# A change to a kernel

A Trainium2 kernel in Tile. Each change is traced through the code before it is run; then its result is given, and at the end why.

## The inputs

From the reference program:

~~~python
D_MODEL = 1024
BATCH = 1
SEQ = 256
DEPTH = 2
CHUNK = 64
N_MIXERS = 2
N_CONV_LAYERS = (DEPTH + 1) // 2
N_RET_LAYERS = DEPTH // 2
CONV_WIDTH = 31
RET_HEADS = 4
RET_QK_DIM = D_MODEL
RET_V_DIM = 2 * D_MODEL
RET_HEAD_QK = RET_QK_DIM // RET_HEADS
RET_HEAD_V = RET_V_DIM // RET_HEADS
ROPE_BASE = 10000.0
N_GROUPS = 4
EXPERTS_PER_GROUP = 8
N_EXPERTS = N_GROUPS * EXPERTS_PER_GROUP
TOP_K_IN_GROUP = 2
EXPERT_FF = D_MODEL // 2
DEEPNORM_ALPHA = (2.0 * DEPTH) ** 0.25
DEEPNORM_BETA = (8.0 * DEPTH) ** -0.25
LN_EPS = 1e-5
kernel_name = "hybrid_conv_retention_hmoe_deepnorm"
_drawn_inputs = setup_inputs
def setup_inputs(seed: int = 0) -> dict:
    key = jax.random.key(seed)
    ks = jax.random.split(key, 26)
    D, F = D_MODEL, EXPERT_FF
    nrm = jax.random.normal
    f32 = jnp.float32
    x = nrm(ks[0], (BATCH, SEQ, D), f32)
    offset = jax.random.randint(ks[1], (BATCH, 1), 0, 4096, dtype=jnp.int32)
    positions = (offset + jnp.arange(SEQ, dtype=jnp.int32)[None, :]).astype(jnp.int32)
    Lc, Lr = N_CONV_LAYERS, N_RET_LAYERS
    return {
        "x": x,
        "positions": positions,
        "conv_w_pw1": nrm(ks[2], (Lc, D, 2 * D), f32) * D ** -0.5,
        "conv_b_pw1": nrm(ks[3], (Lc, 2 * D), f32) * 0.02,
        "conv_w_dw": nrm(ks[4], (Lc, CONV_WIDTH, D), f32) * CONV_WIDTH ** -0.5,
        "conv_b_dw": nrm(ks[5], (Lc, D), f32) * 0.02,
        "conv_ln_g": 1.0 + 0.05 * nrm(ks[6], (Lc, D), f32),
        "conv_ln_b": nrm(ks[7], (Lc, D), f32) * 0.02,
        "conv_w_pw2": nrm(ks[8], (Lc, D, D), f32) * D ** -0.5 * DEEPNORM_BETA,
        "conv_b_pw2": nrm(ks[9], (Lc, D), f32) * 0.02,
        "ret_w_qkvg": nrm(ks[10], (Lr, D, 2 * RET_QK_DIM + 2 * RET_V_DIM), f32) * D ** -0.5,
        "ret_gn_g": 1.0 + 0.05 * nrm(ks[11], (Lr, RET_V_DIM), f32),
        "ret_gn_b": nrm(ks[12], (Lr, RET_V_DIM), f32) * 0.02,
        "ret_w_o": nrm(ks[13], (Lr, RET_V_DIM, D), f32) * RET_V_DIM ** -0.5 * DEEPNORM_BETA,
        "ln1_g": 1.0 + 0.05 * nrm(ks[14], (DEPTH, D), f32),
        "ln1_b": nrm(ks[15], (DEPTH, D), f32) * 0.02,
        "ln2_g": 1.0 + 0.05 * nrm(ks[16], (DEPTH, D), f32),
        "ln2_b": nrm(ks[17], (DEPTH, D), f32) * 0.02,
        "moe_w_grp": nrm(ks[18], (DEPTH, D, N_GROUPS), f32) * D ** -0.5,
        "moe_b_grp": nrm(ks[19], (DEPTH, N_GROUPS), f32) * 0.01,
        "moe_w_route": nrm(ks[20], (DEPTH, D, N_EXPERTS), f32) * D ** -0.5,
        "moe_b_route": nrm(ks[21], (DEPTH, N_EXPERTS), f32) * 0.01,
        "moe_w_gate": nrm(ks[22], (DEPTH, N_EXPERTS, D, F), f32) * D ** -0.5,
        "moe_w_up": nrm(ks[23], (DEPTH, N_EXPERTS, D, F), f32) * D ** -0.5,
        "moe_w_down": nrm(ks[24], (DEPTH, N_EXPERTS, F, D), f32) * F ** -0.5 * DEEPNORM_BETA,
    }
def setup_inputs(seed=0):
    import zlib
    import numpy as np
    out = dict(_drawn_inputs(seed))
    spreads = {}
    factors = {'conv_b_pw1': 5.773,
     'conv_b_dw': 4.317,
     'conv_ln_g': 3.234,
     'conv_ln_b': 6.319,
     'conv_b_pw2': 3.246,
     'ret_gn_g': 4.44,
     'ret_gn_b': 8.0,
     'moe_b_grp': 8.0,
     'moe_b_route': 6.7}
    for name, (base, spread) in spreads.items():
        noise = np.random.default_rng([zlib.crc32(name.encode()), seed]).standard_normal(out[name].shape)
        drawn = base * np.exp(spread * noise) if base else spread * noise
        out[name] = __import__('jax').numpy.asarray(drawn.astype(out[name].dtype))
    for name, factor in factors.items():
        out[name] = (out[name] * factor).astype(out[name].dtype)
    return out
~~~

## The kernel

This version passes the check below. Parts that the changes do not touch are left out, as marked.

~~~python
import math
from collections import deque
from contextlib import ExitStack
import concourse.bass as bass
import concourse.tile as tile
from concourse import mybir
from concourse.masks import make_identity
from concourse._compat import with_exitstack
F32 = mybir.dt.float32
F32R = mybir.dt.float32r
BF = mybir.dt.bfloat16
I32 = mybir.dt.int32
AF = mybir.ActivationFunctionType
OP = mybir.AluOpType
AX = mybir.AxisListType
P = 128
D = 1024
T = 256
KT = 8
DEPTH = 2
NE = 32
FF = 512
CAP = 64
CW = 31
NH = 4
VD = 2048
ALPHA = (2.0 * DEPTH) ** 0.25
EPS = 1e-5
RING = 10
YB = 2
NPOOL, NPE = 10, 3
NCC = 261
DKN = 384
class Weights:
    def __init__(self, nc, ringp, splitp, pieces):
        self.nc, self.ringp, self.splitp, self.pieces = nc, ringp, splitp, pieces
        self.loaded = 0
        self.tiles, self.parts = {}, {}
        self.order = [i for i, (_, sp) in enumerate(pieces) if sp]
        self.nsplit = 0
        self.at = 0
    def load(self, n=1):
        for _ in range(n):
            if self.loaded == len(self.pieces):
                return
            src = self.pieces[self.loaded][0]
            t = self.ringp.tile([P, 2048], F32, tag="ring", name=f"w{self.loaded}")
            v = t.rearrange("p (a b) -> p a b", a=src.shape[1])
            self.nc.sync.dma_start(v, src)
            self.tiles[self.loaded] = v
            self.loaded += 1
    def ahead(self, n):
        done = sum(1 for i in self.order[:self.nsplit] if i >= self.at)
        while done < n and self.nsplit < len(self.order) and self.order[self.nsplit] < self.loaded:
            i = self.order[self.nsplit]
            w = self.tiles.pop(i)
            hi = self.splitp.tile([P, 2048], F32R, tag="hi", name=f"h{i}").rearrange("p (a b) -> p a b", a=w.shape[1])
            lo = self.splitp.tile([P, 2048], F32R, tag="lo", name=f"l{i}").rearrange("p (a b) -> p a b", a=w.shape[1])
            self.nc.scalar.activation(hi, w, AF.Copy)
            self.nc.vector.tensor_tensor(lo, w, hi.bitcast(F32), op=OP.subtract)
            self.parts[i] = (hi, lo)
            self.nsplit += 1
            done += 1
            self.load()
    def take(self):
        i = self.at
        if self.pieces[i][1]:
            if i not in self.parts:
                self.ahead(1)
            self.at += 1
            self.ahead(1)
            return self.parts.pop(i)
        self.at += 1
        return self.tiles.pop(i)
def col_pieces(w, cols, rows, split):
    v = w.rearrange("(k p) f -> p k f", p=P)
    return [(v[:, 4 * r:4 * r + 4, 512 * c:512 * c + 512], split) for c, r in zip(cols, rows)]
@with_exitstack
def trunk(ctx, tc, a, out):
    nc = tc.nc
    ET = mybir.EngineType
    V, S, G, PE = nc.vector, nc.scalar, nc.gpsimd, nc.tensor
    ctx.enter_context(tc.manual_schedule(engines={ET.PE, ET.Activation, ET.DVE, ET.Pool}))
    consts = ctx.enter_context(tc.tile_pool(name="consts", bufs=1))
    ringp = ctx.enter_context(tc.tile_pool(name="ring", bufs=RING))
    splitp = ctx.enter_context(tc.tile_pool(name="split", bufs=2))
    small = ctx.enter_context(tc.tile_pool(name="small", bufs=2))
    handp = ctx.enter_context(tc.tile_pool(name="hand", bufs=4))
    psum = ctx.enter_context(tc.tile_pool(name="psum", bufs=2, space=bass.MemoryType.PSUM))
    def acc1(name):
        return psum.tile([P, 512], F32, tag="acc", name=name, bufs=4)
    def hand(name, dt):
        return handp.tile([P, 4, T], dt, tag="hd", name=name)
    def sm1(name, dt=F32):
        return psum.tile([P, 512], dt, tag="sm", name=name, bufs=4)
    pieces = []
    pw1 = a["conv_w_pw1"][0].rearrange("(k p) f -> p k f", p=P)
    for j in range(4):
        for g in (1, 0):
            pieces.append((pw1[:, :, g * D + j * 256:g * D + j * 256 + 256], False))
    pieces += col_pieces(a["conv_w_pw2"][0], [0, 1, 0, 1], [0, 0, 1, 1], True)
    def moe_pieces(L):
        wg = a["moe_w_gate"][L].rearrange("e (p k) f -> e p k f", k=KT)
        wu = a["moe_w_up"][L].rearrange("e (p k) f -> e p k f", k=KT)
        wd = a["moe_w_down"][L].rearrange("e (p k) f -> e p k f", k=4)
        o = []
        for e in range(NE + 1):
            if e < NE:
                for j in range(2):
                    o.append((wg[e, :, 4 * j:4 * j + 4, :], True))
                    o.append((wu[e, :, 4 * j:4 * j + 4, :], True))
            if e:
                for j in range(2):
                    o.append((wd[e - 1, :, 2 * j:2 * j + 2, :], False))
        return o
    pieces += moe_pieces(0)
    pieces += col_pieces(a["ret_w_qkvg"][0], [c for c in range(12) for _ in range(2)], [0, 1] * 12, True)
    pieces += col_pieces(a["ret_w_o"][0], [0, 1] * 4, [0, 0, 1, 1, 2, 2, 3, 3], True)
    pieces += moe_pieces(1)
    W = Weights(nc, ringp, splitp, pieces)
    cur = consts.tile([P, 2, D], F32, name="cur")
    cstk = ExitStack()
    cp = cstk.enter_context(tc.tile_pool(name="conv", bufs=1))
    pt = cp.tile([P, KT, 36], F32, name="pt")
    S.dma_start(pt, a["conv_par"])
    xT = cp.tile([P, KT, T], F32, tag="xTt", name="xT")
# ... lines 127 to 131 left out
    cc = consts.tile([P, NCC], F32, name="cc")
    nc.sync.dma_start(cc, a["cc"])
    wrt = consts.tile([P, DEPTH, KT, 36], F32, name="wrt")
    nc.sync.dma_start(wrt, a["router_w"])
    brt = consts.tile([36, DEPTH], F32, name="brt")
    nc.sync.dma_start(brt, a["router_b"])
    iota = cc[:, 0:256]
    slot = cc[:, 256:257]
    invf = cc[:, 257:258]
    W.load(RING - 4)
    ident = consts.tile([P, P], F32, name="ident")
    make_identity(nc, ident)
    identb = consts.tile([P, P], BF, name="identb")
    G.tensor_copy(identb, ident)
    onesb = consts.tile([P, P], BF, name="onesb")
    G.memset(onesb, 1.0)
    onesf = consts.tile([P, P], F32, name="onesf")
    G.memset(onesf, 1.0)
    epsc = consts.tile([P, 1], F32, name="epsc")
    G.memset(epsc, EPS)
    hpi = consts.tile([P, 1], F32, name="hpi")
    G.memset(hpi, math.pi / 2)
    triub = consts.tile([P, P], BF, name="triub")
    cosT = consts.tile([P, T], F32, name="cosT")
    sinT = consts.tile([P, T], F32, name="sinT")
    def row_bcast(src, n):
        return bass.AP(tensor=src.tensor, offset=src.offset, ap=[[0, P], [1, n]])
    def load_ln(pool, which, L, tag="ln"):
        t = pool.tile([P, 2, D], F32, tag=tag, name=f"{which}{L}")
        nc.sync.dma_start(t[:, 0], row_bcast(a[which + "_g"][L], D))
        nc.sync.dma_start(t[:, 1], row_bcast(a[which + "_b"][L], D))
        return t[:, 0], t[:, 1]
    def layer_norm(tt, halves, g, b, name):
        st = small.tile([P, 2, 6], F32, tag="bst", name=name + "st")
        for n in range(2):
            V.bn_stats(st[:, n], halves[n])
        mv = small.tile([P, 2], F32, tag="mv", name=name + "mv")
        V.bn_aggr(mv, st)
        std = small.tile([P, 1], F32, tag="std", name=name + "sd")
# ... lines 171 to 174 left out
        r = small.tile([P, 1], F32, tag="rst", name=name + "r")
        V.reciprocal(r, std)
        V.scalar_tensor_tensor(cur[:, tt], cur[:, tt], r, b, op0=OP.mult, op1=OP.add)
    def transposes(tt, evac, perm=False):
        v = cur[:, tt].rearrange("t (p k) -> t k p", k=KT) if perm else cur[:, tt].rearrange("t (k p) -> t k p", p=P)
        for q in range(2):
            ps = sm1(f"tr{tt}{q}").rearrange("p (a b) -> p a b", a=4)
            for k in range(4):
                PE.transpose(ps[:, k], v[:, q * 4 + k], ident)
            evac(ps, tt, q)
    def rotary_tables(rp):
        if True:
            big = rp.tile([P, 2, D], F32, tag="ln", name="rot")
            big = big.rearrange("p a (b t) -> p (a b) t", t=T)
            pi = big[:, 0:2].rearrange("p a t -> p (a t)").bitcast(I32).rearrange("p (t two) -> p t two", two=2)
            src = a["positions"][0]
            nc.gpsimd.dma_start(pi, bass.AP(tensor=src.tensor, offset=src.offset, ap=[[0, P], [1, T]]).bitcast(I32).rearrange("p (t two) -> p t two", two=2))
            ang = big[:, 2]
            nc.gpsimd.tensor_copy(ang, pi[:, :, 0])
            nc.gpsimd.tensor_scalar(ang, ang, invf, None, op0=OP.mult)
            two_pi = 2.0 * math.pi
            import numpy as np
            def top(v, bits):
                m, ex = math.frexp(v)
                return math.ldexp(math.floor(m * 2.0 ** bits) / 2.0 ** bits, ex)
            c1 = top(two_pi, 12)
            c2 = top(two_pi - c1, 12)
            c3 = top(two_pi - c1 - c2, 12)
            c4 = float(np.float32(two_pi - c1 - c2 - c3))
            mag = 1.5 * 2.0 ** 23
            k = big[:, 3]
            tmp = big[:, 4]
            def rnd(o, i, m):
                nc.gpsimd.tensor_scalar(o, i, m, None, op0=OP.add)
                nc.gpsimd.tensor_scalar(o, o, m, None, op0=OP.subtract)
            def sub(part, c):
                nc.gpsimd.tensor_scalar(tmp, part, c, None, op0=OP.mult)
                nc.gpsimd.tensor_tensor(ang, ang, tmp, op=OP.subtract)
            nc.gpsimd.tensor_scalar(k, ang, 1.0 / two_pi, None, op0=OP.mult)
            rnd(k, k, mag)
            ka = big[:, 5]
            kb = big[:, 6]
            rnd(ka, k, mag * 2.0 ** 20)
            nc.gpsimd.tensor_tensor(k, k, ka, op=OP.subtract)
            rnd(kb, k, mag * 2.0 ** 10)
            nc.gpsimd.tensor_tensor(k, k, kb, op=OP.subtract)
            for part, c in ((ka, c1), (kb, c1), (ka, c2), (k, c1), (kb, c2), (ka, c3), (k, c2), (kb, c3),
                            (ka, c4), (k, c3), (kb, c4)):
                sub(part, c)
            nc.gpsimd.tensor_scalar(k, ang, 1.0 / two_pi, None, op0=OP.mult)
            rnd(k, k, mag)
            for c in (c1, c2, c3):
                sub(k, c)
            lim = 3.1415925
            nc.gpsimd.tensor_scalar(ang, ang, lim, -lim, op0=OP.min, op1=OP.max)
            def finish():
                nc.scalar.activation(sinT, ang, AF.Sin)
                nc.scalar.activation(tmp, ang, AF.Abs)
                nc.scalar.activation(cosT, tmp, AF.Sin, bias=hpi, scale=-1.0)
            return finish
    mark = {}
    def conv(front):
        bp2 = cp.tile([P, D], F32, name="bp2")
        nc.sync.dma_start(bp2, row_bcast(a["conv_b_pw2"][0], D))
        lg, lb = load_ln(cp, "ln1", 0)
        h = cp.tile([P, KT, T + CW - 1], F32, name="h")
        G.memset(h[:, :, 0:CW - 1], 0.0)
        cv = cp.tile([P, KT, T], F32, name="cv")
        shift = cp.tile([P, T], F32, name="shift")
        taps = list(range(CW))
        t_pe, t_po, t_dv = taps[:NPE], taps[NPE:NPE + NPOOL], taps[NPE + NPOOL:]
        dgs, sums, gps, ws = {}, {}, {}, {}
        stat = sm1("stat")
        def tap(c, k):
            return h[:, c, k:k + T], pt[:, c, k:k + 1]
        def diags(c):
            dgs[c] = cp.tile([P, NPE, P], F32, tag="dg", name=f"dg{c}", bufs=2)
            for i, k in enumerate(t_pe):
                S.activation(dgs[c][:, i], ident, AF.Copy, scale=pt[:, c, k:k + 1])
        def pointwise(c):
            j, ci = divmod(c, 2)
            if ci == 0:
                ws[j] = (W.take(), W.take())
            ps = sm1(f"pw1_{c}").rearrange("p (a b) -> p a b", a=2)
            for gi, w in ((1, ws[j][0]), (0, ws[j][1])):
                for kt in range(KT):
                    PE.matmul(ps[:, gi], w[:, kt, ci * P:(ci + 1) * P], xT[:, kt], start=kt == 0, stop=kt == KT - 1)
            if ci == 1:
                W.load(2)
            sg = cp.tile([P, T], F32, tag="sg", name=f"sg{c}", bufs=2)
            S.activation(sg, ps[:, 1], AF.Sigmoid, bias=pt[:, c, 35:36])
            V.scalar_tensor_tensor(h[:, c, CW - 1:], ps[:, 0], pt[:, c, 34:35], sg, op0=OP.add, op1=OP.mult)
        def side_taps(c):
            t = [cp.tile([P, T], F32, tag="gp", name=f"gp{c}", bufs=2)]
            for i, k in enumerate(t_po):
                src, wk = tap(c, k)
                if i:
                    t.append(cp.tile([P, T], F32, tag="gt", name=f"gt{c}_{k}", bufs=3))
                S.activation(t[-1], src, AF.Copy, scale=wk)
                if i:
                    G.tensor_tensor(t[0], t[0], t[-1], op=OP.add)
            gps[c] = t[0]
            sums[c] = (acc1(f"dwa{c}"), acc1(f"dwb{c}"))
            for i, k in enumerate(t_pe):
                PE.matmul(sums[c][0][:, :T], dgs[c][:, i], tap(c, k)[0], start=i == 0, stop=i == NPE - 1)
        def main_taps(c):
            for i, k in enumerate(t_dv):
                src, wk = tap(c, k)
                o = sums[c][1 - i % 2][:, :T]
                if i == 0:
                    V.tensor_scalar(o, src, wk, pt[:, c, 31:32], op0=OP.mult, op1=OP.add)
                else:
                    V.scalar_tensor_tensor(o, src, wk, o, op0=OP.mult, op1=OP.add)
        def merge(c):
            V.tensor_tensor(cv[:, c], sums[c][1][:, :T], gps[c], op=OP.add)
            V.tensor_tensor(cv[:, c], sums[c][0][:, :T], cv[:, c], op=OP.add)
            if c == 0:
                ps = sm1("shiftp")
                PE.matmul(ps[:, :T], onesf, cv[:, 0], start=True, stop=True)
                S.activation(shift, ps[:, :T], AF.Copy, scale=1.0 / P)
                V.tensor_tensor(cv[:, 0], cv[:, 0], shift, op=OP.subtract)
            sq = cp.tile([P, T], F32, tag="sq", name=f"sq{c}", bufs=2)
            S.activation(sq, cv[:, c], AF.Square)
            for tt in range(2):
                for i, src in enumerate((cv[:, c], sq)):
                    at = tt * 2 + i
                    PE.matmul(stat[:, at:at + 1], src[:, tt * P:(tt + 1) * P], onesf[:, 0:1],
                              start=c == 0 and at == 0, stop=c == KT - 1, skip_group_check=True)
        for c in range(KT + 2):
            if c < KT:
                diags(c)
                pointwise(c)
            if 1 <= c <= KT:
                if c > 1:
                    merge(c - 2)
                    G.tensor_tensor(gps[c - 1], gps[c - 1], shift, op=OP.subtract)
                main_taps(c - 1)
            if c < KT:
                side_taps(c)
            if c == 3:
                for tt in range(2):
                    S.activation(cur[:, tt], cur[:, tt], AF.Copy, scale=ALPHA)
                    G.tensor_tensor(cur[:, tt], cur[:, tt], bp2, op=OP.add)
            if c == 2:
                V.tensor_scalar(triub, iota[:, 0:P], cc[:, 258:259], None, op0=OP.is_gt)
        W.ahead(2)
        merge(KT - 1)
        accs = [[acc1(f"pw2_{tt}{n}") for n in range(2)] for tt in range(2)]
        for tt in range(2):
            for n in range(2):
                PE.matmul(accs[tt][n], ident, cur[:, tt, n * 512:(n + 1) * 512], start=True, stop=False)
        st = small.tile([P, 2, 2], F32, tag="cst", name="cst")
        S.activation(st, stat[:, 0:4].rearrange("p (a b) -> p a b", a=2), AF.Copy, scale=1.0 / D)
        var = small.tile([P, 2, 2], F32, tag="cst", name="cvar")
        V.tensor_tensor(var[:, :, 0], st[:, :, 0], st[:, :, 0], op=OP.mult)
        V.tensor_tensor(var[:, :, 1], st[:, :, 1], var[:, :, 0], op=OP.subtract)
        S.activation(var[:, :, 1], var[:, :, 1], AF.Sqrt, bias=epsc)
        V.reciprocal(st[:, :, 1], var[:, :, 1])
        V.tensor_tensor(st[:, :, 0], st[:, :, 0], st[:, :, 1], op=OP.mult)
        dg = cp.tile([P, 2, 2, P], F32, name="dgs")
        rows = sm1("rows").rearrange("p (i t) -> p i t", i=2)
        for i in (1, 0):
            for tt in range(2):
                V.tensor_scalar(dg[:, i, tt], ident, st[:, tt, i:i + 1], None, op0=OP.mult)
                PE.matmul(rows[:, i, tt * P:(tt + 1) * P], onesf, dg[:, i, tt], start=True, stop=True)
        sh = cp.tile([P, KT, T], F32R, tag="xTt", name="sh")
        sl = cp.tile([P, KT, T], F32R, name="sl")
        for q in range(4):
            s = slice(q * 2, q * 2 + 2)
            for i, op in ((1, OP.mult), (0, OP.subtract)):
                V.tensor_tensor(cv[:, s], cv[:, s], rows[:, None, i].to_broadcast([P, 2, T]), op=op)
            for c in (2 * q, 2 * q + 1):
                S.activation(cv[:, c], cv[:, c], AF.Silu, bias=pt[:, c, 33:34], scale=pt[:, c, 32:33])
            if q:
                parts(cv, sh, sl, q - 1)
        parts(cv, sh, sl, 3)
        project(lambda kt: sh[:, kt], lambda kt: sl[:, kt], 2, accs)
        for tt in range(2):
            layer_norm(tt, accs[tt], lg, lb, f"lnc{tt}")
            front(tt)
        cstk.close()
    def parts(cv, sh, sl, q):
        s = slice(q * 2, q * 2 + 2)
        V.tensor_copy(sh[:, s], cv[:, s])
        V.tensor_tensor(sl[:, s], cv[:, s], sh[:, s].bitcast(F32), op=OP.subtract)
    def project(sh, sl, nk, accs, before=None):
        for kq in range(nk):
            if before:
                before(kq)
            for n in range(2):
                hi, lo = W.take()
                for tt in range(2):
                    ts = slice(tt * P, (tt + 1) * P)
                    o = accs[tt][n]
                    for k in range(4):
                        kt = kq * 4 + k
                        l = kt == nk * 4 - 1
                        PE.matmul(o, sh(kt)[:, ts], hi[:, k], start=False, stop=False)
                        PE.matmul(o, sh(kt)[:, ts], lo[:, k], start=False, stop=False)
                        PE.matmul(o, sl(kt)[:, ts], hi[:, k], start=False, stop=l)
    def ret_front():
        x = [[hand(f"x{p}{q}", F32R) for q in range(2)] for p in "hl"]
        def evac(ps, tt, q):
            ts = slice(tt * P, (tt + 1) * P)
            S.activation(x[0][q][:, :, ts], ps, AF.Copy)
            V.tensor_tensor(x[1][q][:, :, ts], ps, x[0][q][:, :, ts].bitcast(F32), op=OP.subtract)
        def front(tt):
            transposes(tt, evac)
        mark["x"] = x
        return front
    def retention(front):
        x = mark["x"]
        def xh(kt):
            return x[0][kt // 4][:, kt % 4]
        def xl(kt):
            return x[1][kt // 4][:, kt % 4]
        with tc.tile_pool(name="ret", bufs=1) as rp:
            for tt in range(2):
                G.tensor_scalar(cur[:, tt], cur[:, tt], ALPHA, None, op0=OP.mult)
            qk = rp.tile([P, 2, KT, T], F32, tag="yb", name="qk")
            vv = rp.tile([P, 2, VD], F32, tag="vv", name="vv")
            gg = rp.tile([P, 2, VD], F32, name="gg")
            dms = {}
            def qk_chunk(c):
# ... lines 399 to 410 left out
                for i in range(2):
                    v, o = ps[i], qk[:, c // 2, (c % 2) * 4 + 2 * i:(c % 2) * 4 + 2 * i + 2]
                    t1 = rp.tile([P, 2, T], F32, tag="on", bufs=2, name=f"ro{c}{i}")
# ... lines 414 to 417 left out
            def vg_half(ps, half):
                hi, lo = W.take()
                for k in range(4):
                    kt = half * 4 + k
                    for tt in range(2):
                        ts = slice(tt * P, (tt + 1) * P)
                        PE.matmul(ps[tt], xh(kt)[:, ts], hi[:, k], start=kt == 0, stop=False)
                        PE.matmul(ps[tt], xh(kt)[:, ts], lo[:, k], start=False, stop=False)
                        PE.matmul(ps[tt], xl(kt)[:, ts], hi[:, k], start=False, stop=kt == KT - 1)
            def vg_evac(ps, c, dst):
                cs = slice((c % 4) * 512, (c % 4) * 512 + 512)
                for tt in range(2):
                    S.activation(dst[:, tt, cs], ps[tt], AF.Silu if c >= 8 else AF.Copy)
            def scores(h):
                dm = rp.tile([P, DKN], F32, tag="dm", name=f"dm{h}", bufs=2)
                nc.sync.dma_start(dm, a["decay"][h])
                p = rp.tile([P, DKN], F32, tag="pT", name=f"pT{h}", bufs=2)
# ... lines 435 to 443 left out
            def attend(h, p):
                hs = slice(h * 512, (h + 1) * 512)
                on = []
                for it in range(2):
# ... lines 448 to 451 left out
                    st = small.tile([P, 6], F32, tag="ost", name=f"ost{h}{it}")
                    V.bn_stats(st, po)
                    mv = small.tile([P, 2], F32, tag="mv", name=f"omv{h}{it}")
                    V.bn_aggr(mv, st)
                    std = small.tile([P, 1], F32, tag="std", name=f"osd{h}{it}")
                    S.activation(std, mv[:, 1:2], AF.Sqrt, bias=epsc)
                    r = small.tile([P, 1], F32, tag="rst", name=f"or{h}{it}")
                    V.reciprocal(r, std)
                    o = rp.tile([P, 512], F32, tag="on", name=f"on{h}{it}", bufs=2)
# ... lines 461 to 463 left out
            def finish(h, on):
                hs = slice(h * 512, (h + 1) * 512)
                gng = rp.tile([P, 512], F32, tag="gng", name=f"gng{h}", bufs=1)
                gnb = rp.tile([P, 512], F32, tag="gnb", name=f"gnb{h}", bufs=1)
                nc.sync.dma_start(gng, row_bcast(a["ret_gn_g"][0, hs], 512))
                nc.sync.dma_start(gnb, row_bcast(a["ret_gn_b"][0, hs], 512))
                for tt in range(2):
                    y = on[tt]
                    V.tensor_tensor(y, y, gng, op=OP.mult)
                    V.tensor_tensor(y, y, gnb, op=OP.add)
                    V.tensor_tensor(gg[:, tt, hs], y, gg[:, tt, hs], op=OP.mult)
# ... lines 475 to 493 left out
            yl = rp.tile([P, 2 * KT, T], F32R, tag="yb", name="yl")
            def y_tiles(h):
                for tt in range(2):
                    ps = sm1(f"yt{h}{tt}").rearrange("p (a b) -> p a b", a=4)
                    for k in range(4):
                        PE.transpose(ps[:, k], gg[:, tt, (h * 4 + k) * P:(h * 4 + k + 1) * P], ident)
                    oh = yh[h][:, :, tt * P:(tt + 1) * P]
                    ol = yl[:, h * 4:h * 4 + 4, tt * P:(tt + 1) * P]
                    S.activation(oh, ps, AF.Copy)
                    V.tensor_tensor(ol, ps, oh.bitcast(F32), op=OP.subtract)
# ... lines 504 to 508 left out
            def before(kq):
                if kq < 3:
                    y_tiles(kq + 1)
# ... lines 512 to 515 left out
    def moe_front(L):
        xT = [hand(f"xr{L}{q}", F32) for q in range(2)]
        lgT = consts.tile([36, T], F32, tag="lgT", name=f"lgT{L}")
        lgp = sm1("lg")[:, 0:72].rearrange("p (a b) -> p a b", a=2)
        def evac(ps, tt, q):
            o = xT[q][:, :, tt * P:(tt + 1) * P]
            if q:
                V.tensor_copy(o, ps)
            else:
                S.activation(o, ps, AF.Copy)
        def front(tt):
            transposes(tt, evac, perm=True)
            ts = slice(tt * P, (tt + 1) * P)
            ps = sm1(f"lgT{tt}")
            for kt in range(KT):
                PE.matmul(ps[:36, :P], wrt[:, L, kt], xT[kt // 4][:, kt % 4, ts], start=kt == 0, stop=kt == KT - 1)
            S.activation(lgT[:, ts], ps[:36, :P], AF.Identity, bias=brt[:, L:L + 1])
            PE.transpose(lgp[:, tt], lgT[:, ts], ident[:36, :36])
        mark["lg"] = lgp
        return front
    def moe(L, next_front):
        lgp = mark["lg"]
        with tc.tile_pool(name=f"moe{L}", bufs=1) as mp:
            x1h = mp.tile([P, 2, KT, P], F32R, name="x1h")
            x1l = mp.tile([P, 2, KT, P], F32R, name="x1l")
            comb = mp.tile([P, 2, NE], F32, name="comb")
            posm = mp.tile([P, 2, NE], F32, name="posm")
            posT = mp.tile([NE, T], BF, name="posT")
            flag = mp.tile([1, 1], I32, name="flag")
            with tc.tile_pool(name=f"exp{L}", bufs=1) as ep, tc.tile_pool(name=f"route{L}", bufs=1) as rp:
# ... lines 546 to 563 left out
    def route(L, rp, lgp, comb, posm, posT, flag):
        lg = rp.tile([P, 2, 36], F32, name="lg")
        V.tensor_copy(lg, lgp)
        def t2(n, name):
            return rp.tile([P, 2, n], F32, name=name) if n > 1 else rp.tile([P, 2], F32, name=name)
        def bc(x, n):
            return x[:, :, None].to_broadcast([P, 2, n])
        def first_max(x, n, name):
            m = t2(1, name + "m")
            V.tensor_reduce(m, x, op=OP.max, axis=AX.X)
            eq = t2(n, name + "e")
            V.tensor_tensor(eq, x, bc(m, n), op=OP.is_equal)
            V.scalar_tensor_tensor(eq, eq, -64.0, iota[:, None, :n].to_broadcast([P, 2, n]), op0=OP.mult, op1=OP.add)
            f = t2(1, name + "f")
            V.tensor_reduce(f, eq, op=OP.min, axis=AX.X)
            V.tensor_tensor(eq, eq, bc(f, n), op=OP.is_equal)
            return m, eq
        gm, goh = first_max(lg[:, :, 0:4], 4, "g")
        V.tensor_scalar(goh, goh, 1.0e30, -1.0e30, op0=OP.mult, op1=OP.add)
        gs = t2(4, "gs")
        V.tensor_tensor(gs, lg[:, :, 0:4], bc(gm, 4), op=OP.subtract)
        S.activation(gs, gs, AF.Exp)
        me = t2(32, "me")
        V.tensor_tensor(me.rearrange("p t (g e) -> p t g e", g=4), lg[:, :, 4:36].rearrange("p t (g e) -> p t g e", g=4),
                        goh[:, :, :, None].to_broadcast([P, 2, 4, 8]), op=OP.add)
        m1, oh1 = first_max(me, 32, "a")
        V.scalar_tensor_tensor(me, oh1, -2.0e30, me, op0=OP.mult, op1=OP.add)
        m2, oh2 = first_max(me, 32, "b")
        V.tensor_tensor(m2, m2, m1, op=OP.subtract)
        ex = t2(1, "ex")
        S.activation(ex, m2, AF.Exp)
        mb = rp.tile([P, 2, NE], BF, name="maskb")
        V.tensor_tensor(mb, oh1, oh2, op=OP.add)
        mask = t2(32, "mask")
        V.tensor_tensor(mask, oh1, oh2, op=OP.add)
        pp = sm1("pos")[:, 0:64].rearrange("p (a b) -> p a b", a=2)
        PE.matmul(pp[:, 0], triub, mb[:, 0], start=True, stop=True)
        PE.matmul(pp[:, 1], onesb, mb[:, 0], start=True, stop=False)
        PE.matmul(pp[:, 1], triub, mb[:, 1], start=False, stop=True)
        pg = t2(1, "pg")
        V.tensor_reduce(pg, gs, op=OP.add, axis=AX.X)
        V.reciprocal(pg, pg)
        V.scalar_tensor_tensor(posm, pp, 1.0, mask, op0=OP.add, op1=OP.mult)
        V.tensor_scalar(posm, posm, 1.0, None, op0=OP.subtract)
        def rest():
            g1 = t2(1, "g1")
            V.tensor_scalar(g1, ex, 1.0, None, op0=OP.add)
            V.reciprocal(g1, g1)
            V.tensor_tensor(g1, g1, pg, op=OP.mult)
# ... lines 613 to 616 left out
            posb = rp.tile([P, 2, NE], BF, name="posb")
            V.tensor_copy(posb, posm)
            pt = sm1("posT", BF)
            for tt in range(2):
                PE.transpose(pt[:NE, tt * P:(tt + 1) * P], posb[:, tt], identb)
            V.tensor_copy(posT, pt[:NE, :T])
            over = rp.tile([P, 2, NE], BF, name="over")
            V.tensor_scalar(over, posm, float(CAP), None, op0=OP.is_ge)
            fp = sm1("flag")
            PE.matmul(fp[:1, 0:64], onesb[:, 0:1], over.rearrange("p a b -> p (a b)"), start=True, stop=True)
            ff = rp.tile([1, 1], F32, name="ff")
            V.tensor_reduce(ff, fp[:1, 0:64], op=OP.add, axis=AX.X)
            V.tensor_copy(flag, ff)
        mark["rest"] = rest
    def experts(L, ep, x1h, x1l, comb, posm, posT, mp):
        xg, gsl, hs, s0, ys, ohs = {}, {}, {}, {}, {}, {}
        def one_hots(pr):
            o = ep.tile([P, 2, 2, CAP], F32R, tag="oh", name=f"oh{pr}", bufs=2)
            V.tensor_tensor(o, iota[:, None, None, :CAP].to_broadcast([P, 2, 2, CAP]),
                            posm[:, :, 2 * pr:2 * pr + 2, None].to_broadcast([P, 2, 2, CAP]), op=OP.is_equal)
            ohs[pr] = o
        def gather(pr):
            o = ohs[pr]
            x = ep.tile([P, KT, 2, 2 * CAP], F32R, tag="xg", name=f"xg{pr}", bufs=2)
            for q in range(4):
                ps = sm1(f"gp{pr}{q}").rearrange("p (k e h c) -> p k e h c", k=2, e=2, h=2)
                for k in range(2):
                    for h, src in enumerate((x1h, x1l)):
                        for tt in range(2):
                            PE.matmul(ps[:, k, :, h], src[:, tt, q * 2 + k], o[:, tt], start=tt == 0, stop=tt == 1)
                S.activation(x[:, q * 2:q * 2 + 2], ps.rearrange("p k e h c -> p k e (h c)"), AF.Copy)
            xg[pr] = x
        def slot_gates(pr):
            e, o = 2 * pr, ohs[pr]
            gp = sm1(f"gs{pr}")
            for j in range(2):
                for tt in range(2):
                    PE.matmul(gp[:CAP, j:j + 1], o[:, tt, j].bitcast(F32), comb[:, tt, e + j:e + j + 1],
                              start=tt == 0, stop=tt == 1)
            g = ep.tile([CAP, 2], F32, tag="gsl", name=f"gsl{pr}", bufs=2)
            V.tensor_copy(g, gp[:CAP, 0:2])
            gsl[pr] = g
        def gate_up(e):
            x = xg[e // 2]
            ps = [acc1(f"gu{e}{m}") for m in range(2)]
            for j in range(2):
                for m in range(2):
                    hi, lo = W.take()
                    for k in range(4):
                        kt = j * 4 + k
                        l = x[:, kt, e % 2]
                        PE.matmul(ps[m], l, hi[:, k], start=kt == 0, stop=False)
                        PE.matmul(ps[m], l, lo[:, k], start=False, stop=kt == KT - 1)
            gl = ep.tile([CAP, 2, 512], F32, tag="gl", name=f"gl{e}")
            gu = ep.tile([CAP, 2, 512], F32, tag="gu", name=f"gus{e}")
            for m in range(2):
                S.activation(gl[:, m], ps[m][CAP:P], AF.Copy)
                V.tensor_tensor(gu[:, m], ps[m][0:CAP], gl[:, m], op=OP.add)
            S.activation(gl[:, 0], gu[:, 0], AF.Silu)
            h = ep.tile([CAP, 4, P], F32, tag="h", name=f"h{e}")
            V.scalar_tensor_tensor(h.rearrange("s k p -> s p k"), gl[:, 0].rearrange("s (p k) -> s p k", k=4),
                                   gsl[e // 2][:, e % 2:e % 2 + 1], gu[:, 1].rearrange("s (p k) -> s p k", k=4),
                                   op0=OP.mult, op1=OP.mult)
            hs[e] = h
            W.ahead(2)
        def turn(e):
            h = hs[e]
            p = sm1(f"hT{e}")[:, 0:256].rearrange("p (k c) -> p k c", k=4)
            for k in range(4):
                PE.transpose(p[:, k], h[:, k], ident[:CAP, :CAP])
            hs[e] = ep.tile([P, 4, CAP], F32, tag="h32", name=f"h32{e}", bufs=2)
            S.activation(hs[e], p, AF.Copy)
        def down(e):
            h, pr, j = hs.pop(e), e // 2, e % 2
            if j == 0:
                ys[pr] = [acc1(f"y{pr}{n}") for n in range(2)]
            for q in range(2):
                w = W.take()
                for k in range(2):
                    kt = q * 2 + k
                    for n in range(2):
                        PE.matmul(ys[pr][n][j * CAP:(j + 1) * CAP], h[:, kt], w[:, k, n * 512:(n + 1) * 512],
                                  start=kt == 0, stop=kt == 3)
                W.load()
        def spread(pr):
            sp = sm1(f"sp{pr}")
            for j in range(2):
                e = 2 * pr + j
                PE.matmul(sp[j * CAP:(j + 1) * CAP, :T], identb[:NE, e:e + 1].to_broadcast([NE, CAP]), posT,
                          start=True, stop=True)
            s = ep.tile([P, T], F32R, tag="s0", name=f"s0{pr}", bufs=2)
            V.tensor_scalar(s, sp[:, :T], slot, None, op0=OP.is_equal)
            yh, yl = [hand(f"y{p}{pr}", F32R).rearrange("p a t -> p (a t)").rearrange("p (n c) -> p n c", n=2) for p in "hl"]
            for n in range(2):
                S.activation(yh[:, n], ys[pr][n], AF.Copy)
                V.tensor_tensor(yl[:, n], ys[pr][n], yh[:, n].bitcast(F32), op=OP.subtract)
            s0[pr], ys[pr] = s, (yh, yl)
        def scatter(pr):
            for tt in range(2):
                for n in range(2):
                    ps = sm1(f"sc{pr}{tt}{n}")
                    for i in range(2):
                        PE.matmul(ps, s0[pr][:, tt * P:(tt + 1) * P], ys[pr][i][:, n], start=i == 0, stop=i == 1)
                    o = cur[:, tt, n * 512:(n + 1) * 512]
                    V.tensor_tensor(o, ps, o, op=OP.add)
        one_hots(0)
        gather(0)
        W.ahead(2)
        mark["rest"]()
        for e in range(NE + 1):
            if e < NE:
                if e == 0:
                    slot_gates(0)
                gate_up(e)
            if e >= 3 and e % 2:
                scatter((e - 3) // 2)
            if e:
                down(e - 1)
                if e % 2 == 0:
                    spread(e // 2 - 1)
            if e % 2 == 0 and e + 2 < NE:
                one_hots(e // 2 + 1)
                gather(e // 2 + 1)
                slot_gates(e // 2 + 1)
            if e < NE:
                turn(e)
            if L == 0 and e == 4:
                mark["rot"] = rotary_tables(mp)
            if L == 0 and e == 10:
                mark["rot"]()
        scatter(NE // 2 - 1)
    def overflow(L, x1h, x1l, comb, posm):
        wg = a["moe_w_gate"][L].rearrange("e (p k) f -> e p k f", k=KT)
        wu = a["moe_w_up"][L].rearrange("e (p k) f -> e p k f", k=KT)
        wd = a["moe_w_down"][L].rearrange("e (p k) f -> e p k f", k=4)
        x32 = [x1h.bitcast(F32), x1l.bitcast(F32)]
        with tc.tile_pool(name=f"ov{L}", bufs=1) as op:
            with tc.For_i(0, NE) as e:
                es = bass.ds(e, 1)
                pe = op.tile([P, 2], F32, name="pe")
                nc.vector.tensor_copy(pe, posm[:, :, es].rearrange("p a b -> p (a b)"))
                ce = op.tile([P, 2], F32, name="ce")
                nc.vector.tensor_copy(ce, comb[:, :, es].rearrange("p a b -> p (a b)"))
                for r in range(1, T // CAP):
                    o = op.tile([P, 2, CAP], F32, tag="o", name=f"o{r}")
                    nc.vector.tensor_tensor(o, iota[:, None, r * CAP:(r + 1) * CAP].to_broadcast([P, 2, CAP]),
                                            pe[:, :, None].to_broadcast([P, 2, CAP]), op=OP.is_equal)
                    xg = op.tile([P, KT, CAP], F32, tag="xg", name=f"xg{r}")
                    ps = sm1(f"og{r}").rearrange("p (k c) -> p k c", k=KT)
                    for kt in range(KT):
                        for i in range(4):
                            nc.tensor.matmul(ps[:, kt], x32[i // 2][:, i % 2, kt], o[:, i % 2], start=i == 0, stop=i == 3)
                    nc.vector.tensor_copy(xg, ps)
                    gp = sm1(f"ogs{r}")
                    for tt in range(2):
                        nc.tensor.matmul(gp[:CAP, 0:1], o[:, tt], ce[:, tt:tt + 1], start=tt == 0, stop=tt == 1)
                    g = op.tile([CAP, 1], F32, tag="g", name=f"g{r}")
# ... lines 774 to 777 left out
                    s = op.tile([CAP, T], F32, tag="s", name=f"s{r}")
                    nc.vector.tensor_copy(s, pt[:CAP, :T])
                    gu = [acc1(f"ogu{r}{m}") for m in range(2)]
                    for m, wsrc in enumerate((wg, wu)):
                        for kt in range(KT):
                            w = op.tile([P, 512], F32, tag="w", name=f"w{r}{m}{kt}", bufs=2)
                            nc.sync.dma_start(w, wsrc[es, :, kt, :].rearrange("o p f -> (o p) f"))
                            nc.tensor.matmul(gu[m][:CAP], xg[:, kt], w, start=kt == 0, stop=kt == KT - 1)
                    sg = op.tile([CAP, 512], F32, tag="sg", name=f"sg{r}")
                    nc.scalar.activation(sg, gu[0][:CAP], AF.Silu)
                    h = op.tile([CAP, 4, P], F32, tag="h", name=f"h{r}")
                    nc.vector.scalar_tensor_tensor(h.rearrange("s k p -> s p k"), sg.rearrange("s (p k) -> s p k", k=4), g,
                                                   gu[1][:CAP].rearrange("s (p k) -> s p k", k=4),
                                                   op0=OP.mult, op1=OP.mult)
                    pt = sm1(f"oh{r}")[:, 0:256].rearrange("p (k c) -> p k c", k=4)
                    for k in range(4):
                        nc.tensor.transpose(pt[:, k], h[:, k], ident[:CAP, :CAP])
                    ht = op.tile([P, 4, CAP], F32, tag="ht", name=f"ht{r}")
                    nc.vector.tensor_copy(ht, pt)
                    y = [acc1(f"oy{r}{n}") for n in range(2)]
                    for n in range(2):
                        for kt in range(4):
                            w = op.tile([P, 512], F32, tag="w", name=f"wd{r}{n}{kt}", bufs=2)
                            nc.sync.dma_start(w, wd[es, :, kt, n * 512:(n + 1) * 512].rearrange("o p f -> (o p) f"))
                            nc.tensor.matmul(y[n][:CAP], ht[:, kt], w, start=kt == 0, stop=kt == 3)
                    ysb = op.tile([CAP, 2, 512], F32, tag="y", name=f"y{r}")
# ... lines 804 to 811 left out
    def out_front():
        def front(tt):
            nc.sync.dma_start(out[0, tt * P:(tt + 1) * P, :], cur[:, tt])
        return front
# ... lines 816 to 821 left out
    cc = np.zeros((P, NCC), np.float32)
# ... lines 823 to 848 left out
_INS = ["x", "positions", "conv_w_pw1", "conv_w_pw2", "conv_b_pw2", "ret_w_qkvg", "ret_gn_g", "ret_gn_b", "ret_w_o",
        "ln1_g", "ln1_b", "ln2_g", "ln2_b", "moe_w_gate", "moe_w_up", "moe_w_down"]
def kernel(**inputs):
# ... lines 852 to 856 left out
    for n, v in _layout(inputs).items():
# ... lines 858 to 860 left out
        aps[n] = nc.dram_tensor(f"in_{n}_dram", v.shape, mybir.dt.from_np(v.dtype), kind="ExternalInput").ap()
    out = nc.dram_tensor("out_0_dram", (1, T, D), F32, kind="ExternalOutput").ap()
# ... lines 863 to 867 left out
~~~

## The check

Each version is built for the chip and then run in the instruction-level simulator with its race detector on. The run must end, and the outputs must be finite and agree with the reference within bounds. A version can fail by a data race, a semaphore race, a deadlock, NaN or inf, wrong values, a read of memory that it has not written, or a refusal by the build. The simulator fills memory that was never written with NaN and refuses most reads of bytes that still belong to an earlier tile. Tile gives a tile its slot at its first write; tiles of one tag take their slots in the order in which the code first writes them, while other ready work may be reordered; a deadlock over slots is found when the kernel is built.

## Change 1, to the kernel above

~~~diff
--- before.py
+++ after.py
@@ -105,12 +105,11 @@
         wd = a["moe_w_down"][L].rearrange("e (p k) f -> e p k f", k=4)
         o = []
         for e in range(NE + 1):
-            if e < NE:
-                for j in range(2):
+            for j in range(2):
+                if e < NE:
                     o.append((wg[e, :, 4 * j:4 * j + 4, :], True))
                     o.append((wu[e, :, 4 * j:4 * j + 4, :], True))
-            if e:
-                for j in range(2):
+                if e:
                     o.append((wd[e - 1, :, 2 * j:2 * j + 2, :], False))
         return o
     pieces += moe_pieces(0)
@@ -243,7 +242,7 @@
         shift = cp.tile([P, T], F32, name="shift")
         taps = list(range(CW))
         t_pe, t_po, t_dv = taps[:NPE], taps[NPE:NPE + NPOOL], taps[NPE + NPOOL:]
-        dgs, sums, gps, ws = {}, {}, {}, {}
+        dgs, sums, gps, ws, sqs = {}, {}, {}, {}, {}
         stat = sm1("stat")
         def tap(c, k):
             return h[:, c, k:k + T], pt[:, c, k:k + 1]
@@ -259,28 +258,34 @@
             for gi, w in ((1, ws[j][0]), (0, ws[j][1])):
                 for kt in range(KT):
                     PE.matmul(ps[:, gi], w[:, kt, ci * P:(ci + 1) * P], xT[:, kt], start=kt == 0, stop=kt == KT - 1)
+                    if gi and kt == 3 and c:
+                        pe_taps(c - 1)
             if ci == 1:
                 W.load(2)
             sg = cp.tile([P, T], F32, tag="sg", name=f"sg{c}", bufs=2)
             S.activation(sg, ps[:, 1], AF.Sigmoid, bias=pt[:, c, 35:36])
             V.scalar_tensor_tensor(h[:, c, CW - 1:], ps[:, 0], pt[:, c, 34:35], sg, op0=OP.add, op1=OP.mult)
+            sums[c] = (acc1(f"dwa{c}"), acc1(f"dwb{c}"))
+        def pe_taps(c):
+            for i, k in enumerate(t_pe):
+                PE.matmul(sums[c][0][:, :T], dgs[c][:, i], tap(c, k)[0], start=i == 0, stop=i == NPE - 1,
+                          skip_group_check=True)
         def side_taps(c):
             t = [cp.tile([P, T], F32, tag="gp", name=f"gp{c}", bufs=2)]
             for i, k in enumerate(t_po):
                 src, wk = tap(c, k)
                 if i:
-                    t.append(cp.tile([P, T], F32, tag="gt", name=f"gt{c}_{k}", bufs=3))
+                    t.append(cp.tile([P, T], F32, tag="gt", name=f"gt{c}_{k}", bufs=5))
                 S.activation(t[-1], src, AF.Copy, scale=wk)
                 if i:
                     G.tensor_tensor(t[0], t[0], t[-1], op=OP.add)
+            if c:
+                G.tensor_tensor(t[0], t[0], shift, op=OP.subtract)
             gps[c] = t[0]
-            sums[c] = (acc1(f"dwa{c}"), acc1(f"dwb{c}"))
-            for i, k in enumerate(t_pe):
-                PE.matmul(sums[c][0][:, :T], dgs[c][:, i], tap(c, k)[0], start=i == 0, stop=i == NPE - 1)
         def main_taps(c):
             for i, k in enumerate(t_dv):
                 src, wk = tap(c, k)
-                o = sums[c][1 - i % 2][:, :T]
+                o = sums[c][1 if i < 2 else 1 - i % 2][:, :T]
                 if i == 0:
                     V.tensor_scalar(o, src, wk, pt[:, c, 31:32], op0=OP.mult, op1=OP.add)
                 else:
@@ -293,32 +298,35 @@
                 PE.matmul(ps[:, :T], onesf, cv[:, 0], start=True, stop=True)
                 S.activation(shift, ps[:, :T], AF.Copy, scale=1.0 / P)
                 V.tensor_tensor(cv[:, 0], cv[:, 0], shift, op=OP.subtract)
-            sq = cp.tile([P, T], F32, tag="sq", name=f"sq{c}", bufs=2)
-            S.activation(sq, cv[:, c], AF.Square)
+            sqs[c] = cp.tile([P, T], F32, tag="sq", name=f"sq{c}", bufs=2)
+            S.activation(sqs[c], cv[:, c], AF.Square)
+        def stats(c):
             for tt in range(2):
-                for i, src in enumerate((cv[:, c], sq)):
+                for i, src in enumerate((cv[:, c], sqs[c])):
                     at = tt * 2 + i
                     PE.matmul(stat[:, at:at + 1], src[:, tt * P:(tt + 1) * P], onesf[:, 0:1],
                               start=c == 0 and at == 0, stop=c == KT - 1, skip_group_check=True)
-        for c in range(KT + 2):
-            if c < KT:
-                diags(c)
-                pointwise(c)
-            if 1 <= c <= KT:
-                if c > 1:
-                    merge(c - 2)
-                    G.tensor_tensor(gps[c - 1], gps[c - 1], shift, op=OP.subtract)
-                main_taps(c - 1)
-            if c < KT:
-                side_taps(c)
+        diags(0)
+        for c in range(KT):
+            pointwise(c)
+            if c + 1 < KT:
+                diags(c + 1)
+            if c:
+                merge(c - 1)
+            side_taps(c)
+            main_taps(c)
+            if c:
+                stats(c - 1)
+            if c == 0:
+                V.tensor_scalar(triub, iota[:, 0:P], cc[:, 258:259], None, op0=OP.is_gt)
             if c == 3:
                 for tt in range(2):
                     S.activation(cur[:, tt], cur[:, tt], AF.Copy, scale=ALPHA)
                     G.tensor_tensor(cur[:, tt], cur[:, tt], bp2, op=OP.add)
-            if c == 2:
-                V.tensor_scalar(triub, iota[:, 0:P], cc[:, 258:259], None, op0=OP.is_gt)
+        pe_taps(KT - 1)
         W.ahead(2)
         merge(KT - 1)
+        stats(KT - 1)
         accs = [[acc1(f"pw2_{tt}{n}") for n in range(2)] for tt in range(2)]
         for tt in range(2):
             for n in range(2):
@@ -629,7 +637,7 @@
             V.tensor_copy(flag, ff)
         mark["rest"] = rest
     def experts(L, ep, x1h, x1l, comb, posm, posT, mp):
-        xg, gsl, hs, s0, ys, ohs = {}, {}, {}, {}, {}, {}
+        xg, gsl, hs, s0, ys, ohs, gus, wds = {}, {}, {}, {}, {}, {}, {}, {}
         def one_hots(pr):
             o = ep.tile([P, 2, 2, CAP], F32R, tag="oh", name=f"oh{pr}", bufs=2)
             V.tensor_tensor(o, iota[:, None, None, :CAP].to_broadcast([P, 2, 2, CAP]),
@@ -656,24 +664,28 @@
             g = ep.tile([CAP, 2], F32, tag="gsl", name=f"gsl{pr}", bufs=2)
             V.tensor_copy(g, gp[:CAP, 0:2])
             gsl[pr] = g
-        def gate_up(e):
-            x = xg[e // 2]
-            ps = [acc1(f"gu{e}{m}") for m in range(2)]
-            for j in range(2):
-                for m in range(2):
-                    hi, lo = W.take()
-                    for k in range(4):
-                        kt = j * 4 + k
-                        l = x[:, kt, e % 2]
-                        PE.matmul(ps[m], l, hi[:, k], start=kt == 0, stop=False)
-                        PE.matmul(ps[m], l, lo[:, k], start=False, stop=kt == KT - 1)
+        def gate_up(e, i):
+            j, m = divmod(i, 2)
+            if i == 0:
+                gus[e] = [acc1(f"gu{e}{m}") for m in range(2)]
+            hi, lo = W.take()
+            for k in range(4):
+                kt = j * 4 + k
+                l = xg[e // 2][:, kt, e % 2]
+                PE.matmul(gus[e][m], l, hi[:, k], start=kt == 0, stop=False)
+                PE.matmul(gus[e][m], l, lo[:, k], start=False, stop=kt == KT - 1)
+            if i < 3:
+                W.ahead(2)
+        def hidden(e):
+            ps = gus.pop(e)
             gl = ep.tile([CAP, 2, 512], F32, tag="gl", name=f"gl{e}")
             gu = ep.tile([CAP, 2, 512], F32, tag="gu", name=f"gus{e}")
             for m in range(2):
                 S.activation(gl[:, m], ps[m][CAP:P], AF.Copy)
                 V.tensor_tensor(gu[:, m], ps[m][0:CAP], gl[:, m], op=OP.add)
+            W.ahead(2)
             S.activation(gl[:, 0], gu[:, 0], AF.Silu)
-            h = ep.tile([CAP, 4, P], F32, tag="h", name=f"h{e}")
+            h = ep.tile([CAP, 4, P], F32, tag="h", name=f"h{e}", bufs=2)
             V.scalar_tensor_tensor(h.rearrange("s k p -> s p k"), gl[:, 0].rearrange("s (p k) -> s p k", k=4),
                                    gsl[e // 2][:, e % 2:e % 2 + 1], gu[:, 1].rearrange("s (p k) -> s p k", k=4),
                                    op0=OP.mult, op1=OP.mult)
@@ -686,18 +698,19 @@
                 PE.transpose(p[:, k], h[:, k], ident[:CAP, :CAP])
             hs[e] = ep.tile([P, 4, CAP], F32, tag="h32", name=f"h32{e}", bufs=2)
             S.activation(hs[e], p, AF.Copy)
-        def down(e):
-            h, pr, j = hs.pop(e), e // 2, e % 2
-            if j == 0:
+        def down(e, kt):
+            pr, j = e // 2, e % 2
+            if j == 0 and kt == 0:
                 ys[pr] = [acc1(f"y{pr}{n}") for n in range(2)]
-            for q in range(2):
-                w = W.take()
-                for k in range(2):
-                    kt = q * 2 + k
-                    for n in range(2):
-                        PE.matmul(ys[pr][n][j * CAP:(j + 1) * CAP], h[:, kt], w[:, k, n * 512:(n + 1) * 512],
-                                  start=kt == 0, stop=kt == 3)
+            if kt % 2 == 0:
+                wds[e] = W.take()
+            for n in range(2):
+                PE.matmul(ys[pr][n][j * CAP:(j + 1) * CAP], hs[e][:, kt], wds[e][:, kt % 2, n * 512:(n + 1) * 512],
+                          start=kt == 0, stop=kt == 3)
+            if kt % 2:
                 W.load()
+            if kt == 3:
+                hs.pop(e)
         def spread(pr):
             sp = sm1(f"sp{pr}")
             for j in range(2):
@@ -722,29 +735,44 @@
         one_hots(0)
         gather(0)
         W.ahead(2)
+        W.ahead(2)
         mark["rest"]()
-        for e in range(NE + 1):
+        slot_gates(0)
+        one_hots(1)
+        for e in range(NE + 2):
             if e < NE:
-                if e == 0:
-                    slot_gates(0)
-                gate_up(e)
-            if e >= 3 and e % 2:
+                gate_up(e, 0)
+            if e >= 2:
+                down(e - 2, 3)
+                if e % 2:
+                    spread((e - 3) // 2)
+            if 1 <= e <= NE:
+                turn(e - 1)
+            if e < NE:
+                gate_up(e, 1)
+            if 1 <= e <= NE:
+                down(e - 1, 0)
+            if e < NE:
+                gate_up(e, 2)
+            if e % 2 and e >= 3:
                 scatter((e - 3) // 2)
-            if e:
-                down(e - 1)
-                if e % 2 == 0:
-                    spread(e // 2 - 1)
+            if 1 <= e <= NE:
+                down(e - 1, 1)
+            if e < NE:
+                gate_up(e, 3)
+                hidden(e)
+            if 1 <= e <= NE:
+                down(e - 1, 2)
             if e % 2 == 0 and e + 2 < NE:
-                one_hots(e // 2 + 1)
-                gather(e // 2 + 1)
-                slot_gates(e // 2 + 1)
-            if e < NE:
-                turn(e)
+                pr = e // 2 + 1
+                gather(pr)
+                slot_gates(pr)
+                if 2 * pr + 2 < NE:
+                    one_hots(pr + 1)
             if L == 0 and e == 4:
                 mark["rot"] = rotary_tables(mp)
             if L == 0 and e == 10:
                 mark["rot"]()
-        scatter(NE // 2 - 1)
     def overflow(L, x1h, x1l, comb, posm):
         wg = a["moe_w_gate"][L].rearrange("e (p k) f -> e p k f", k=KT)
         wu = a["moe_w_up"][L].rearrange("e (p k) f -> e p k f", k=KT)
~~~

### Trace

1. The hunks, in order.
 - `moe_pieces`: weight order per e becomes wg0, wu0, wd0, wg1, wu1, wd1 (ring tiles and split tags).
 - `sqs` dict: replaces the local `sq`.
 - `pointwise`: calls `pe_taps(c - 1)` inside the gate matmuls (kt 3) and creates `sums[c]` (acc banks).
 - `pe_taps`: the diagonal matmuls move out of `side_taps`, with `skip_group_check`.
 - `side_taps`: gt bufs go 3 to 5, and the shift subtraction moves in.
 - `main_taps`: taps 0 and 1 both go to `sums[c][1]`.
 - `merge`/`stats`: split apart; the conv loop is reordered, `pe_taps(KT - 1)` follows it, and triub moves to c == 0.
 - `experts`: `gate_up` is cut into four quarters plus `hidden`, `down` into four kt steps; h gets bufs 2; the loop runs to NE + 1.

2. Weight order. Does each `take` get its own piece? For a middle e the calls are `gate_up(e, 0)`, `gate_up(e, 1)`, `down(e-1, 0)`, `gate_up(e, 2)`, `gate_up(e, 3)`, `down(e-1, 2)`. `divmod(i, 2)` gives (j, m), so the takes are wg0, wu0, wd0, wg1, wu1, wd1, exactly as listed. For e = 0 no wd is listed or taken. For e = 32 only wd0 and wd1 are. The orders agree.

3. Split slots, two per tag. Can `W.ahead(2)` wait on a slot whose readers come later on PE? In `gate_up` the matmuls are emitted before `if i < 3: W.ahead(2)`; for i = 3 the call sits in `hidden`. The third hi/lo pair therefore waits on matmuls already in the queue, and the inner `ahead(1)` of `take` finds one pair already split. The two calls before the loop add nothing past two. Closed by the position of the `ahead` lines.

4. Conv, first trip, c = 0. `pointwise(0)` runs; `if gi and kt == 3 and c:` is false, so no `pe_taps`. `sums[0] = (acc1("dwa0"), acc1("dwb0"))` creates symbolic tiles and writes nothing. `diags(1)` follows, then `side_taps(0)`, which no longer issues PE matmuls, then `main_taps(0)`.

5. Tap counts: NPE = 3, NPOOL = 10, so t_dv holds 31 - 13 = 18 taps, i = 0..17. The destinations under `o = sums[c][1 if i < 2 else 1 - i % 2]` are: i = 0, dwb0, a plain `tensor_scalar` write; i = 1, dwb0, read and written; i = 2, dwb0; i = 3, `1 - 1` = 0, so dwa0. That instruction is `V.scalar_tensor_tensor(o, src, wk, o, op0=OP.mult, op1=OP.add)`: it reads dwa0 as its second tensor.

6. Who has written dwa0 by then? Its only other writer is `pe_taps(0)`: `PE.matmul(sums[c][0][:, :T], dgs[c][:, i], ...)`. The calls are in `pointwise(c)` for c - 1, and once after the loop for KT - 1. `pe_taps(0)` is thus reached inside `pointwise(1)`, in the next trip, after the whole of `main_taps(0)`. In the old loop `side_taps(c)` held these matmuls in trip c and `main_taps(c - 1)` came in the following trip, so the write preceded the read. The new order reverses the pair.

7. Might scheduling put PE first? Dependences come from the order in which the code emits accesses, and here the DVE read is emitted first. The later matmul is a write after that access and must wait for it. With `manual_schedule` covering PE and DVE, nothing printed lets the matmul overtake. DVE tap i = 3 is the first access to tile dwa0, and it reads before it writes. The first four acc tiles have had no earlier acc occupant in the printed code, so the bank is unwritten for c = 0; for later c it would hold an older tile's bytes.

8. A middle trip, c = 4: `pointwise(4)` issues `pe_taps(3)`, `merge(3)` evacuates, and `main_taps(4)` starts on dwa4 at i = 3 while `pe_taps(4)` waits for trip 5. The last, c = 7: `main_taps(7)` runs in the loop and `pe_taps(KT - 1)` after it. All eight chunks have the reversal.

9. Were the read somehow let through, would the sums be right? `start=i == 0` makes the first matmul overwrite: the Trainium skill's PSUM page states that a first_mm matmul clears the written bits and overwrites its output data. The eight DVE taps i = 3, 5, ..., 17 in bank 0 would be discarded before `merge(c)`. The initial garbage would go with them, leaving finite but wrong values. This second fault is met later than the read.

10. The rest of conv. `shift` is written by `merge(0)` in trip 1 before `side_taps(1)` subtracts it, and `if c:` leaves chunk 0 alone. `sqs[c-1]` is written in `merge(c-1)` and read by `stats(c-1)` in the same trip. `diags(c+1)` reuses the dg slot of c-1, whose matmuls were emitted in `pointwise(c)`. These hold. gt grows by 2 KiB and h by 2 KiB; totals cannot be formed from the printed lines.

11. The pair indices in `experts`. spread(pr) at e = 2pr + 3 follows `down(2pr+1, 3)`; e = 33 gives spread(15) and scatter(15). `one_hots(pr + 1)` takes the oh slot of pr - 1 after its gates and gather. `hs[e]` is filled by `turn(e)` one trip before `down(e, 1)` and still held at `down(e, 3)`.

12. Do the acc slots there deadlock? y0 is held from trip 1 to `spread(0)` in trip 3, after `gate_up(3, 0)`. Taken from free slots, gu2 uses gu1's banks and gu3 uses gu2's, freed by `hidden(2)`. No cycle arises with a free list; a strict rotation would put gu3 on y0's bank, but the lines do not show one.

13. Weighing. The early read of dwa0 is certain on every schedule and falls in the first conv chunk, ahead of the lost taps of step 9 and of any doubt in `experts`. The forecast is a read of PSUM not yet written, at tap i = 3 of `main_taps(0)`; should that read be tolerated, wrong values would follow.

Verdict before the run: it reads memory that it has not written, or goes out of bounds (chance of passing: 3 in 100).

### Result

The version read memory that it had not written, or went out of bounds.

~~~text
RuntimeError: Attempt to read data for psum tensor dwa0_168 (id: 4) accessed memory that's uninitialized
~~~

## Trying a fix

Steps 5 to 7 found this fault, and step 9 its successor: the message's `dwa0_168` is step 6's `dwa0`; 168 and id 4 only label the tensor. Keeping every DVE tap in `sums[c][1]` cures both for all eight chunks and leaves the deferred `pe_taps` alone.

~~~diff
--- before.py
+++ after.py
@@ -286,5 +286,5 @@
             for i, k in enumerate(t_dv):
                 src, wk = tap(c, k)
-                o = sums[c][1 if i < 2 else 1 - i % 2][:, :T]
+                o = sums[c][1][:, :T]
                 if i == 0:
                     V.tensor_scalar(o, src, wk, pt[:, c, 31:32], op0=OP.mult, op1=OP.add)
~~~

Tap 0 writes `dwb` with `tensor_scalar`, and taps 1 to 17 add to it. `dwa` is written only by `pe_taps`, whose first matmul overwrites, and `merge` adds both banks afterwards. No tile or slot is added. The 18 taps now form one chain, so fp32 rounding changes slightly and could move a close routing choice. A fault in the reordered `experts` may still lie behind the first one; its indices, takes and slots appear consistent. Chance of passing: 87 in 100.

The patched version passed the check.

The run confirms the cause and, for the simulator, the patch (not run on a chip). It cures the fault: no DVE tap touches `dwa` any more, so the late `pe_taps` has nothing to discard. It gives up the alternation over two banks. The same line serves all eight chunks, so no other place needs mending. "168 and id 4 only label the tensor" rests on no printed line.

## Why change 1 failed

A read-modify-write needs an earlier write of the bytes it reads, emitted before it. In the passing kernel `side_taps(c)` issued the matmuls in trip c, and `main_taps(c)` ran a trip later.

A chip would be harmed (not run): by the Trainium skill's PSUM page a first_mm matmul overwrites its output, so the later matmul would discard the taps already summed in `dwa`.

The trace in hindsight. The forecast was right. Steps 5 and 6 decided it, and the result confirms the ordering argument of step 7.

Step 11 is false in "one trip before `down(e, 1)`": `turn(e)` and `down(e, 1)` are both issued in trip e + 1, and `turn` comes first, so the read is still ordered.

Step 6 misnames the old loop's call: `main_taps(c - 1)` stood in trip c itself, before `side_taps(c)`, and it is chunk c's own `main_taps` that came in the following trip. Its conclusion, that the write preceded the read, stands. Step 7's "for later c it would hold an older tile's bytes" is too broad by its own count, since `dwa1` is also among the first four acc tiles; the case c = 0, which decided the forecast, is unaffected.

Step 9's second fault, eight lost taps, recounts correctly. The `experts` code of steps 11 and 12 is unchanged in the patched version, which settles the open slot doubt of step 12 for that check. The main cause rested on no left-out line; that no earlier acc tile held the bank was shown for the printed lines alone, as step 7 says.

To carry over. When a change moves the matmuls that start an accumulation in PSUM later in the code, check that every read-modify-write that adds to their output moves after them too, or goes to other bytes, beginning with the first one that reads it.
